# A change to a kernel

A Trainium2 kernel in Tile. Each change is traced through the code before it is run; then its result is given, and at the end why.

## The inputs

From the reference program:

~~~python
D_MODEL = 1024
BATCH = 1
SEQ = 512
DEPTH = 1
D_RNN = D_MODEL
N_RNN_BLOCKS = 16
RNN_BLOCK = D_RNN // N_RNN_BLOCKS
RNN_CONV_W = 4
RNN_CONV_LEFT = 2
RG_C = 8.0
N_DIR = 2
N_HEADS = 8
HEAD_DIM = 64
V_DIM = 2 * HEAD_DIM
ATTN_WIDTH = N_HEADS * V_DIM
QK_WIDTH = N_HEADS * 2 * HEAD_DIM
ROPE_DIM = HEAD_DIM // 4
ROPE_THETA = 500000.0
Q_BLOCK = 128
N_BRANCHES = 2
D_FF = 2816
FFN_CONV_W = 3
FFN_CONV_LEFT = 1
N_MOD = 6
NORM_EPS = 1e-6
IN_SIZES = (D_RNN, D_RNN, QK_WIDTH, QK_WIDTH, ATTN_WIDTH, N_BRANCHES * D_MODEL)
IN_COLS = sum(IN_SIZES)
IN_SPLITS = tuple(int(v) for v in np.cumsum(IN_SIZES)[:-1])
kernel_name = "hybrid_rglru_diffattn_convffn_encoder_block"
_first_inputs = setup_inputs
~~~

The reference program's inputs, by name, type and shape:

~~~text
x: float32 [1, 512, 1024]
c: float32 [1, 1024]
positions: int32 [1, 512]
w_ada: float32 [1, 1024, 6144]
b_ada: float32 [1, 6144]
norm1_g: float32 [1, 1024]
w_in: float32 [1, 1024, 7168]
conv_rnn_w: float32 [1, 4, 1024]
conv_rnn_b: float32 [1, 1024]
w_rg_a: float32 [1, 2, 16, 64, 64]
b_rg_a: float32 [1, 2, 1024]
w_rg_i: float32 [1, 2, 16, 64, 64]
b_rg_i: float32 [1, 2, 1024]
rg_lambda: float32 [1, 2, 1024]
w_rnn_o: float32 [1, 1024, 1024]
lam_q1: float32 [1, 64]
lam_k1: float32 [1, 64]
lam_q2: float32 [1, 64]
lam_k2: float32 [1, 64]
subln_g: float32 [1, 128]
w_attn_o: float32 [1, 1024, 1024]
w_out: float32 [1, 1024, 1024]
norm2_g: float32 [1, 1024]
w_up: float32 [1, 1024, 5632]
conv_ffn_w: float32 [1, 3, 5632]
conv_ffn_b: float32 [1, 5632]
w_down: float32 [1, 2816, 1024]
final_g: float32 [1024]
~~~

## The kernel

This version passes the check below. Parts that the changes do not touch are left out, as marked.

~~~python
import math
from collections import deque
from contextlib import ExitStack
import numpy as np
import concourse.bass as bass
import concourse.tile as tile
from concourse import mybir
F32 = mybir.dt.float32
F32R = mybir.dt.float32r
I32 = mybir.dt.int32
AF = mybir.ActivationFunctionType
ALU = mybir.AluOpType
AX = mybir.AxisListType
P = 128
D = 1024
S = 512
NK = D // P
HEADS = 8
DFF = 2816
NF = DFF // P
EPS = 1e-6
LAM_INIT = 0.8 - 0.6 * math.exp(0.0)
SLOTS = 74
LAG, LAGP = 2, 2
WARM = 6, 2, 4
ADAPS, ADAPS0 = 8, 21
ADA, ADA0, ADAN = 1, 5, 2
FILL = dict(first=48, gate=15, decay=24, scan=18)
STEP = 9, 9
HI, LO = 0, 1
POOL_LOW = tuple(range(31, 60, 3))
SOFT = 2, 2, 1
NORM = 2, 3
LAST = (5,) * 4 + (4,) * 4
UPN = 1
CONV = 2, 2, 2
TRIG = 50
GS = 1, 1, 0, 1
GQ, GK = 1, 0
GBA = tuple(range(8))
FETCH, AHEAD = 4, 2
VEC = {}
_n = 0
for _name, _w in (
    ("c", 8), ("b_ada", 48), ("norm1_g", 8), ("conv_rnn_w", 32), ("conv_rnn_b", 8),
    ("b_rg_a", 16), ("b_rg_i", 16), ("rg_lambda", 16), ("subln_g", 1), ("norm2_g", 8),
    ("conv_ffn_w", 132), ("conv_ffn_b", 44), ("final_g", 8), ("lam_q", 2), ("lam_k", 2),
):
    VEC[_name] = (_n, _w)
    _n += _w
NVEC = _n
CI, CS, CF = 0, 128, 192
NCONST = 194
def build(nc, tc, ctx, a, out, dbg=None):
    V, A, G, T = nc.vector, nc.scalar, nc.gpsimd, nc.tensor
    sub, add, mult = ALU.subtract, ALU.add, ALU.mult
    PSUM = bass.MemoryType.PSUM
    keep = ctx.enter_context(tc.tile_pool(name="keep", bufs=1))
    heap = ctx.enter_context(tc.tile_pool(name="heap", bufs=1))
    wraw = ctx.enter_context(tc.tile_pool(name="wraw", bufs=4))
    wsp = ctx.enter_context(tc.tile_pool(name="wsp", bufs=4))
    tiny = ctx.enter_context(tc.tile_pool(name="tiny", bufs=4))
    pmm = ctx.enter_context(tc.tile_pool(name="pmm", bufs=2, space=PSUM))
    pone = ctx.enter_context(tc.tile_pool(name="pone", bufs=1, space=PSUM))
    psc = ctx.enter_context(tc.tile_pool(name="psc", bufs=2, space=PSUM))
    ctx.enter_context(tc.manual_schedule())
    unused, slot_of = deque(range(SLOTS)), {}
    def H(name, dt=F32):
        n = unused.popleft()
        t = heap.tile([P, S], dt, tag=f"s{n}", name=name)
        slot_of[id(t)] = n, t
        return t
    def free(*tiles):
        for t in tiles:
            if isinstance(t, (list, tuple)):
                free(*t)
            else:
                unused.append(slot_of.pop(id(t))[0])
    def bank(name):
        return pmm.tile([P, S], F32, tag="mm", name=name)
    nbank = [0]
    def bank_any(name):
        nbank[0] += 1
        return bank(name) if nbank[0] % 2 else bank1(name, "pt" if nbank[0] % 4 else "po")
    def bank1(name, tag):
        return pone.tile([P, S], F32, tag=tag, name=name)
    def bank2(name):
        return psc.tile([P, 2, S], F32, tag="sc", name=name)
    def dump(name, ap):
        if dbg is not None and name in dbg:
            nc.sync.dma_start(dbg[name], ap)
    now, tasks = [0], []
    def advance(task):
        n = next(task[1], None)
        if n is None:
            tasks.remove(task)
        else:
            task[0] = now[0] + n
    def spawn(gen, delay=0):
        task = [now[0] + delay, gen]
        tasks.append(task)
        if not delay:
            advance(task)
    def tick(n=1):
        for _ in range(n):
            now[0] += 1
            for task in list(tasks):
                if task[0] <= now[0]:
                    advance(task)
    def until(ready):
        while not ready():
            assert tasks
            tick()
    def low(hi, src, lo, engine=V):
        engine.tensor_tensor(lo, src, hi.bitcast(F32), sub)
    def mm3(ps, w, x, start, stop):
        T.matmul(ps, w[0], x[0], start=start, stop=False)
        T.matmul(ps, w[0], x[1], start=False, stop=False)
        T.matmul(ps, w[1], x[0], start=False, stop=stop)
    on_vector = [False]
    specs, raws, split_, fetched, popped = [], deque(), deque(), [0], [0]
    def load(src, n):
        raw = wraw.tile([P, n], F32, tag="raw", name=f"raw{fetched[0]}")
        nc.sync.dma_start(raw, src)
        return raw
    def fetch(ahead):
        while fetched[0] < min(len(specs), popped[0] + ahead):
            raws.append((load(*specs[fetched[0]]), specs[fetched[0]][1], fetched[0]))
            fetched[0] += 1
    def split_next(delay, first, second):
        raw, n, i = raws.popleft()
        w = []
        split_.append(w)
        def task():
            yield first
            hi = wsp.tile([P, n], F32R, tag="whi", name=f"whi_{i}")
            lo = wsp.tile([P, n], F32R, tag="wlo", name=f"wlo_{i}")
            if on_vector[0]:
                V.tensor_copy(hi, raw)
            else:
                A.copy(hi, raw)
            yield second
            low(hi, raw, lo, G if i in POOL_LOW else V)
            w.extend((hi, lo))
        spawn(task(), delay)
    def block():
        if not split_:
            split_next(0, 1, 1)
        w = split_.popleft()
        until(lambda: w)
        popped[0] += 1
        fetch(FETCH)
        n = 0
        while raws and len(split_) < AHEAD:
            split_next(1 + 4 * n, HI, LO)
            n += 1
        return w
    jobs, finished = deque(), [0]
    def dense(src, x, name, done, nk=NK, bank=bank):
        blocks = [(k, min(8, nk - k)) for k in range(0, nk, 8)]
        specs.extend((src[:, k * P : (k + n) * P], n * P) for k, n in blocks)
        def emit():
            ps = None
            for k0, n in blocks:
                w = block()
                ps = ps or bank(name)
                for k in range(n):
                    hi = w[0][:, k * P : (k + 1) * P]
                    T.matmul(ps, hi, x[k0 + k][0], start=k0 + k == 0, stop=False)
                    T.matmul(ps, hi, x[k0 + k][1], start=False, stop=False)
                    yield 2
                for k in range(n):
                    lo = w[1][:, k * P : (k + 1) * P]
                    T.matmul(ps, lo, x[k0 + k][0], start=False, stop=k0 + k == nk - 1)
                    yield 1
            spawn(done(ps))
        jobs.append(emit)
    def values(src, x, name, done):
        specs.extend((src[:, c * 1024 : c * 1024 + 1024], 1024) for c in range(2))
        def emit():
            ps, w = {}, []
            for t, c in ((0, 0), (2, 0), (0, 1), (1, 0), (1, 1), (2, 1), (3, 0), (3, 1)):
                if c == len(w):
                    w.append(block())
                if t // 2 not in ps:
                    ps[t // 2] = bank(f"{name}{t}")
                o = ps[t // 2][:, (t % 2) * 256 : (t % 2) * 256 + 256]
                for k in range(4):
                    ww = [b[:, k * 256 : k * 256 + 256] for b in w[c]]
                    xs = [b[:, t * P : (t + 1) * P] for b in x[4 * c + k]]
                    mm3(o, xs, ww, c + k == 0, c + k == 4)
                    yield 1.5
                if t % 2 and c:
                    spawn(done(t // 2, ps[t // 2]))
        jobs.append(emit)
    def stream():
        while jobs:
            yield from jobs.popleft()()
            finished[0] += 1
            yield 0
    st, owed, limit = stream(), [0], [1e9]
    def run(n):
        while n > 0 and finished[0] < limit[0]:
            r = next(st)
            n -= r
            owed[0] += r
            while owed[0] >= 3:
                owed[0] -= 3
                tick()
    vec = keep.tile([P, NVEC], F32, name="vec")
    con = keep.tile([P, NCONST], F32, name="con")
    nc.scalar.dma_start(vec, a["vec"])
    x = []
    for k in range(NK):
        t = H(f"x{k}")
        nc.sync.dma_start(t, a["xT"][k])
        x.append(t)
    nc.scalar.dma_start(con, a["const"])
    ident = con[:, CI : CI + P]
    def v(name, j=0, n=1):
        return vec[:, VEC[name][0] + j : VEC[name][0] + j + n]
    ones = keep.tile([P, P], F32, name="ones")
    G.memset(ones, 1.0)
    mod = keep.tile([P, 6, NK], F32, name="mod")
    bada = v("b_ada", 0, 48).rearrange("p (t k) -> p t k", t=6)
    cact = keep.tile([P, NK], F32, name="cact")
    sums_ada = {}
    def ada(g, wait=0, gap=0):
        accs = H(f"ada{g}")
        acc = [accs[:, :256], accs[:, 256:]]
        raws = []
        for c in range(4):
            raws.append(H(f"adaw{g}{c}"))
            nc.sync.dma_start(raws[c], a["w_ada"][g][:, c * S : c * S + S])
        yield wait
        for c, raw in enumerate(raws):
            w = [raw[:, :256], raw[:, 256:]]
            s = [cact[:, 2 * c + i : 2 * c + i + 1] for i in range(2)]
            if c == 0:
                V.tensor_scalar(acc[0], w[0], s[0], None, mult)
                A.activation(acc[1], w[1], AF.Copy, scale=s[1])
            else:
                V.scalar_tensor_tensor(acc[0], w[0], s[0], acc[0], mult, add)
                if c < 3:
                    t = H(f"adat{g}{c}")
                    A.activation(t[:, :256], w[1], AF.Copy, scale=s[1])
                    G.tensor_tensor(acc[1], acc[1], t[:, :256], add)
                    free(t)
                else:
                    V.scalar_tensor_tensor(acc[0], w[1], s[1], acc[0], mult, add)
            free(raw)
            yield gap
        V.tensor_tensor(acc[0], acc[0], acc[1], add)
        sums_ada[g] = accs
    def now_ada(g):
        for _ in ada(g):
            pass
    def ada_end(*groups):
        ps = bank1(f"adaps{groups[0]}", "pt")
        for n, g in enumerate(groups):
            until(lambda: g in sums_ada)
            accs = sums_ada.pop(g)
            for j in range(2):
                o = ps[:, 2 * n + j : 2 * n + j + 1]
                T.matmul(o, accs[:, j * P : (j + 1) * P], ones[:, 0:1], start=True, stop=True)
            free(accs)
        g, n = groups[0], 2 * len(groups)
        if g < 8:
            o, b = mod[:, 0:2, g], bada[:, 0:2, g]
        else:
            f = slice(2 * g, 2 * g + n)
            o, b = mod.rearrange("p t k -> p (t k)")[:, f], v("b_ada", 2 * g, n)
        V.tensor_tensor(o, ps[:, :n], b, add)
    def inverse_rms(ss, n, r, q):
        A.activation(r, ss, AF.Abs_reciprocal_sqrt, scale=1.0 / n)
        newton(ss, n, r, q)
    def newton(ss, n, r, q):
        V.tensor_tensor(q, r, r, mult)
        V.scalar_tensor_tensor(q, q, -0.5 / n, ss, mult, mult)
        V.scalar_tensor_tensor(r, q, 1.5, r, add, mult)
    gl, ga, gb, qk, vs, yab, mg, act, val, xg, xc, parts, gws, sums, squared = ({} for _ in range(15))
    x2 = []
    convs = [0]
    MASK = [(i + 8) % 16 if i < 16 else i for i in range(32)]
    def kept(store, name, scalar=()):
        def done(m):
            def task(ps):
                store[m] = H(f"{name}{m}")
                if m in scalar:
                    A.copy(store[m], ps)
                else:
                    V.tensor_copy(store[m], ps)
                yield
            return task
        return done
    def value(g):
        def task(t, ps):
            hi, lo = H(f"vs{g}{t}h", F32R), H(f"vs{g}{t}l", F32R)
            A.copy(hi, ps)
            yield 1
            low(hi, ps, lo)
            vs[g, t] = [(u, u.rearrange("p (u f) -> p u f", u=2)) for u in (hi, lo)]
        return task
    def rotary(head, j):
        def task(ps):
            nm = f"{head}{j}"
            t, sh = H("rt" + nm), H("rs" + nm)
            V.stream_shuffle(sh, ps, MASK)
            while len(angles) < 3:
                yield 1
            V.tensor_tensor(t, ps, cosT[j], mult)
            G.tensor_tensor(sh, sh, sinT[j], mult)
            yield 2
            G.tensor_tensor(t, t, sh, add)
            yield 2
            own, other = (slice(0, 64), slice(64, 128)), (slice(64, 128), slice(0, 64))
            if j == 0:
                qs = [H(f"qs{head}{c}", F32R) for c in range(2)]
                for c in range(2):
                    A.copy(qs[c][own[c]], t[own[c]])
                yield 1
                for c in range(2):
                    (G if GQ else V).tensor_tensor(qs[c][other[c]], t[own[c]], qs[c][own[c]].bitcast(F32), sub)
                    yield 1
                qk[head] = [qs]
            else:
                kh = [H(f"kh{head}{c}", F32R) for c in range(2)]
                kl = [H(f"kl{head}{c}", F32R) for c in range(2)]
                for c in range(2):
                    A.copy(kh[c][own[c]], t[own[c]])
                yield 1
                for c in range(2):
                    nc.sync.dma_start(kh[c][other[c]].bitcast(F32), kh[c][own[c]].bitcast(F32))
                    (G if GK else V).tensor_tensor(kl[c][own[c]], t[own[c]], kh[c][own[c]].bitcast(F32), sub)
                    yield 2
                for c in range(2):
                    nc.sync.dma_start(kl[c][other[c]].bitcast(F32), kl[c][own[c]].bitcast(F32))
                while head not in qk:
                    yield 1
                qk[head] += [kh, kl]
            free(t, sh)
        return task
    def gated(m):
        def task(ps):
            V.tensor_tensor(ga[m], ps, ga[m], mult)
            yield
        return task
    def merged(m):
        def task(ps):
            V.tensor_tensor(gb[m], ps, gb[m], mult)
            V.tensor_tensor(gb[m], gb[m], ga[m], add)
            yield 1
            if m == 3:
                dump("mg", gb[m])
            hi, lo = H(f"mg{m}h", F32R), H(f"mg{m}l", F32R)
            A.copy(hi, gb[m])
            yield 1
            low(hi, gb[m], lo)
            free(ga[m], gb[m])
            mg[m] = hi, lo
        return task
    def residual(m, t, name, f=slice(0, S), scaled=False):
        def task(ps):
            if name == "ss2" and f.start == 0:
                x[m] = H(f"xx{m}")
                nc.sync.dma_start(x[m], a["xT"][m])
            V.scalar_tensor_tensor(x[m][:, f], ps[:, f], mod[:, t, m : m + 1], x[m][:, f], mult, add)
            if (name, m) not in sums:
                sums[name, m] = H(f"{name}{m}")
            sq = sums[name, m]
            yield 1
            A.activation(sq[:, f], x[m][:, f], AF.Square)
            if scaled:
                xg[m] = H(f"xg{m}")
                A.activation(xg[m], x[m], AF.Copy, scale=v("final_g", m))
            yield 1
            if m == 1:
                V.scalar_tensor_tensor(sums[name, 0][:, f], sq[:, f], D * EPS / P, sums[name, 0][:, f], add, add)
            elif 1 < m < NK - 1:
                (G if m < NK - 2 else V).tensor_tensor(sums[name, 0][:, f], sums[name, 0][:, f], sq[:, f], add)
            if 0 < m < NK - 1 and f.stop == S:
                free(sums.pop((name, m)))
            squared[name, m, f.start] = True
            if f.stop - f.start == S:
                squared[name, m, S // 2] = True
        return task
    def conv(ps, name, w, b, left, order):
        o = H(name)
        A.activation(o, ps, AF.Identity, bias=b, scale=w(left))
        yield 1
        for k in order:
            s = k - left
            to, of = (slice(-s, S), slice(0, S + s)) if s < 0 else (slice(0, S - s), slice(s, S))
            V.scalar_tensor_tensor(o[:, to], ps[:, of], w(k), o[:, to], mult, add)
        return o
    def conv_rnn():
        taps = 0, 1, 3
        def w(m, k):
            return v("conv_rnn_w", 8 * k + m)
        def spans(k):
            s = k - 2
            return (slice(-s, S), slice(0, S + s)) if s < 0 else (slice(0, S - s), slice(s, S))
        def first_tap(m):
            xc[m] = H(f"xc{m}")
            A.activation(xc[m], xr[m], AF.Identity, bias=v("conv_rnn_b", m), scale=w(m, 2))
# ... lines 406 to 432 left out
    def gate_operand(m):
        hi, lo = H(f"xs{m}h", F32R), H(f"xs{m}l", F32R)
        A.copy(hi, xc[m])
        yield 1
        low(hi, xc[m], lo, G if GS[2] and m > 1 else V)
        parts[m] = hi, lo
    def gate_weights(m):
        raw = H(f"gwr{m}")
        nc.sync.dma_start(raw, a["w_rg"][m])
        yield 8
        hi, lo = H(f"gw{m}h", F32R), H(f"gw{m}l", F32R)
        A.copy(hi, raw)
        yield 1
        low(hi, raw, lo, G if GS[3] else V)
        free(raw)
        gws[m] = hi, lo
    def ffn(f, j):
        def task(ps):
            m = f + NF * j
            w = lambda k: v("conv_ffn_w", 44 * k + m)
            t = yield from conv(ps, f"fc{f}{j}", w, v("conv_ffn_b", m), 1, (0, 2))
            if j == 0:
                val[f] = t
                return
            yield 1
            A.activation(t, t, AF.Silu)
            yield 1
            G.tensor_tensor(t, t, val[f], mult)
            yield 2
            hi, lo = H(f"ac{f}h", F32R), H(f"ac{f}l", F32R)
            A.copy(hi, t)
            yield 1
            low(hi, t, lo)
            if f == NF - 1:
                dump("act", t)
            free(t, val[f])
            act[f] = hi, lo
        return task
    def xr7(ps):
        xr.append(ps)
        yield
    def last_down():
        k0 = range(0, NF, 8)
        specs.extend((a["w_down"][NK - 1][:, k * P : min(k + 8, NF) * P], min(8, NF - k) * P) for k in k0)
    yr, rg = kept(gl, "gl"), kept(ga, "ga")
    h2, xr, h = [], [], []
    def jobs_of_head(j):
        dense(a["w_q"][j], h, f"pq{j}", rotary(j, 0))
        dense(a["w_k"][j], h, f"pk{j}", rotary(j, 1))
        if j % 2 == 0:
            values(a["w_v"][j // 2], h, f"v{j // 2}", value(j // 2))
    dense(a["w_xr7"], h, "xr7", xr7, bank=lambda name: bank1(name, "pt"))
    for c in "y0 y1 y2 g0 g1 y3 y4 g2 g3 y5 y6 g4 g5 y7 g6 g7".split():
        m = int(c[1])
        if c[0] == "y":
            dense(a["w_yr"][m], h, f"yr{m}", yr(m))
        else:
            dense(a["w_ga"][m], h, f"ga{m}", rg(m))
    jobs_of_head(0)
    for m in range(NK):
        dense(a["w_rnn_o"][m], yab, f"ro{m}", gated(m), bank=bank_any)
    for j in range(1, HEADS):
        jobs_of_head(j)
    keep_b = kept(gb, "gb", GBA)
    for m in range(NK):
        dense(a["w_gb"][m], h, f"gb{m}", keep_b(m))
    on = {}
    for m in range(NK):
        dense(a["w_attn_o"][m], on, f"ao{m}", merged(m), bank=bank_any)
    for m in range(NK - 2):
        dense(a["w_out"][m], mg, f"op{m}", residual(m, 2, "ss2"), bank=bank_any)
    for f in range(2, NF):
        for j in range(2):
            dense(a["w_up"][f + NF * j], h2, f"up{f}{j}", ffn(f, j), bank=bank_any)
    for m in range(NK - 1):
        dense(a["w_down"][m], act, f"dn{m}", residual(m, 5, "ss3", scaled=True), NF, bank=bank_any)
    last_down()
    sp = keep.tile([P, 16], F32, name="sp")
    nsp = keep.tile([P, 16], F32, name="nsp")
    lp = keep.tile([P, 2], F32, name="lp")
    nlam = keep.tile([P, 1], F32, name="nlam")
    def rates():
        y, z, q = (keep.tile([P, 16], F32, name=f"sp{i}") for i in range(3))
        lam = v("rg_lambda", 0, 16)
        V.tensor_tensor(lp, v("lam_q", 0, 2), v("lam_k", 0, 2), mult)
        ps = bank1("lamps", "po")
        T.matmul(ps[:, 0:2], ones, lp, start=True, stop=True)
        A.activation(y, lam, AF.Abs)
        A.activation(y, y, AF.Exp, scale=-1.0)
# ... lines 522 to 539 left out
    HALVES = (slice(0, 256), slice(256, 512))
    warm = keep.tile([P, 1], F32, name="warm")
    am = keep.tile([P, 2, NK], F32, name="am")
    def warm_up(n):
        for _ in range(n):
            T.matmul(xr[0], zeros[:, :P], zeros, start=True, stop=True)
    zeros = H("zeros", F32R)
    V.memset(zeros.bitcast(F32), 0.0)
    wide = [bank2(f"xrw{m}") for m in range(2)]
# ... lines 549 to 578 left out
    whi = wsp.tile([P, 7 * P], F32R, tag="whi", name="whi0")
    wlo = wsp.tile([P, 7 * P], F32R, tag="wlo", name="wlo0")
# ... lines 581 to 588 left out
    f0, f1 = HALVES
# ... lines 590 to 619 left out
    whi = wsp.tile([P, 7 * P], F32R, tag="whi", name="whi_1")
    A.copy(whi, w1)
    hf = {}
    def scaled_x(k):
        hf[k] = H(f"hf{k}")
        G.tensor_tensor(hf[k], x[k], rstd, mult)
        free(x[k])
    scaled_x(1)
    for k in range(NK):
# ... lines 629 to 633 left out
        for n, (i, j, m, f) in enumerate(passes):
# ... lines 635 to 652 left out
            if n == (ADAPS if k else ADAPS0) and k + 1 < NK:
# ... lines 654 to 659 left out
                wlo = wsp.tile([P, 7 * P], F32R, tag="wlo", name=f"wlo_{k + 1}")
                V.tensor_tensor(wlo, w1, whi.bitcast(F32), sub)
                following = whi, wlo
                if k + 2 < NK:
# ... lines 664 to 666 left out
                    whi = wsp.tile([P, 7 * P], F32R, tag="whi", name=f"whi_{k + 2}")
# ... lines 668 to 678 left out
    def turns():
        posi, ang, n1 = H("posi", I32), H("ang"), H("n1")
        nc.sync.dma_start(posi, a["positions"].broadcast_to([P, S]))
        yield 12
        V.tensor_copy(n1, posi)
        V.tensor_scalar(ang, n1, con[:, CF : CF + 1], None, mult)
        MAGIC = 12582912.0
        c1 = 6.28125
        c2 = float(np.float32(np.round((2 * math.pi - c1) * 2**21) / 2**21))
        c3 = float(np.float32(2 * math.pi - c1 - c2))
        pi_lo = float(np.nextafter(np.float32(math.pi), np.float32(0)))
        for o, turn, shift in ((sinT[1], 0.0, 0.0), (cosT[1], 0.25, 1.0)):
            n2 = o
            yield 4
            V.tensor_scalar(n1, ang, 1.0 / (2 * math.pi), turn, mult, add)
            V.tensor_scalar(n1, n1, MAGIC, MAGIC, add, sub)
            yield 4
            V.scalar_tensor_tensor(n2, n1, -c1, ang, mult, add)
            if shift:
                V.tensor_scalar(n2, n2, float(np.float32(math.pi / 2)), None, add)
            yield 4
            V.scalar_tensor_tensor(n2, n1, -c2, n2, mult, add)
            V.scalar_tensor_tensor(n2, n1, -c3, n2, mult, add)
            V.tensor_scalar(n2, n2, pi_lo, -pi_lo, ALU.min, ALU.max)
            angles.append(o)
        free(posi, ang, n1)
    def turned():
        until(lambda: len(angles) == 2)
        for o in angles:
            A.activation(o, o, AF.Sin)
        def signed():
            yield 3
            V.tensor_scalar(sinT[1], sinT[1], con[:, CF + 1 : CF + 2], None, mult)
            V.tensor_scalar(sinT[0], sinT[1], 0.125, None, mult)
            V.tensor_scalar(cosT[0], cosT[1], 0.125, None, mult)
            angles.append(0)
        spawn(signed())
        dump("cos", cosT[1])
    def gates(b):
        un = []
        def gate(m, d, pri, r, i):
            A.activation(r, pri[:, 0, :], AF.Sigmoid, bias=v("b_rg_a", 8 * d + m))
            A.activation(i, pri[:, 1, :], AF.Sigmoid, bias=v("b_rg_i", 8 * d + m))
            yield 2
            G.tensor_tensor(i, i, xc[m], mult)
            if d:
                free(xc[m])
        for m in (2 * b, 2 * b + 1):
            until(lambda: m in parts and m in gws)
            xs, gw = parts.pop(m), gws.pop(m)
            for d in range(2):
                if m == 0:
                    until(lambda: convs[0] >= (4, 6)[d])
                pri = bank2(f"pri{m}{d}")
                for i, j in ((0, d), (1, 2 + d)):
                    mm3(pri[:, i, :], [t[:, j * P : (j + 1) * P] for t in gw], xs, True, True)
                    tick()
                r, i = H(f"r{m}{d}"), H(f"i{m}{d}")
                spawn(gate(m, d, pri, r, i))
                un.append((m, d, r, i))
                run(FILL["gate"])
            free(xs, gw)
        for m in (2 * b - 4, 2 * b - 3):
            if m >= 0:
                until(lambda: m in ga)
                A.activation(ga[m], ga[m], AF.Sigmoid)
        return un
    def decays(un):
        r = []
        def decay(r_, dec, th):
            V.tensor_tensor(r_, dec, dec, mult)
            V.scalar_tensor_tensor(th, r_, 1.0, th, add, mult)
            yield
        for m, d, r_, i in un:
            c = 8 * d + m
            dec, th = H(f"dec{m}{d}"), H(f"th{m}{d}")
            A.activation(dec, r_, AF.Exp, scale=nsp[:, c : c + 1])
            A.activation(th, r_, AF.Tanh, scale=sp[:, c : c + 1])
            spawn(decay(r_, dec, th), 2)
            r.append((m, d, r_, i, dec, th))
            run(FILL["decay"] / 4)
        return r
    def scans(b, un):
        hd = {}
        def scan(m, d, r, i, dec, th):
            G.tensor_tensor(i, i, th, mult)
            yield 2
            if d == 0:
                V.tensor_tensor_scan(r, dec, i, 0.0, mult, add)
            else:
                V.tensor_tensor_scan(r[:, ::-1], dec[:, ::-1], i[:, ::-1], 0.0, mult, add)
            free(i, dec, th)
            hd[d] = r
            if d == 0:
                return
            other = hd[0]
            yield 1
            (G if GS[0] else V).tensor_tensor(r, r, other, add)
            free(other)
            if m == 3:
                dump("hr", r)
            yield 2 if GS[0] else 1
            V.tensor_tensor(r, r, gl[m], mult)
            free(gl[m])
            yield 1
            hi, lo = H(f"ya{m}h", F32R), H(f"ya{m}l", F32R)
            A.copy(hi, r)
            yield 2
            low(hi, r, lo, G if GS[1] else V)
            free(r)
            yab[m] = hi, lo
        for m in (2 * b, 2 * b + 1):
            until(lambda: m in gl)
            A.activation(gl[m], gl[m], AF.Gelu_apprx_tanh)
        for u in un:
            A.activation(u[5], u[5], AF.Sqrt)
            spawn(scan(*u), 1)
            run(FILL["scan"] / 4)
    spawn(turns(), TRIG)
    spawn(gate_weights(2), 20)
    spawn(gate_weights(3), 24)
    run(FILL["first"])
    un = gates(0)
    on_vector[0] = True
    for b in range(NK // 2):
        un = decays(un)
        for m in (2 * b + 2, 2 * b + 3):
            if m < NK:
                spawn(gate_operand(m), 2 * (m % 2))
        scans(b, un)
        if b == 1:
            turned()
        for m in (2 * b + 4, 2 * b + 5):
            if m < NK:
                spawn(gate_weights(m), 4 + 8 * (m % 2))
        if b + 1 < NK // 2:
            un = gates(b + 1)
    limit[0] = 1 + 16 + 3
    run(1e9)
    on_vector[0] = False
    for m in range(4, NK):
        A.activation(ga[m], ga[m], AF.Sigmoid)
    until(lambda: len(yab) == NK)
    for g in range(8, 16):
        limit[0] += 1
        spawn(ada(g, 8, 1))
        run(1e9)
    until(lambda: len(sums_ada) == 8)
    free([yab[m] for m in range(NK)])
    ada_end(*range(8, 16))
    dump("ma", ga[3])
    oT, wt, po, p = {}, {}, {}, {}
    def softmax(n, head, qt, sc):
        nm = f"{head}{qt}"
        mx = tiny.tile([P, 2], F32, tag="mx", name=f"mx{nm}")
        sm = tiny.tile([P, 2], F32, tag="sm", name=f"sm{nm}")
        V.tensor_reduce(mx, sc, AX.X, ALU.max, negate=True)
# ... lines 836 to 842 left out
        A.activation(e[0], e[0], AF.Copy, scale=sm[:, 0:1])
# ... lines 844 to 847 left out
    def scores(n, head, qt):
        until(lambda: len(qk.get(head, ())) == 3)
        qs, kh, kl = qk[head]
        sc = bank2(f"sc{head}{qt}")
        f = slice(qt * P, (qt + 1) * P)
        for c in range(2):
            T.matmul(sc[:, c, :], qs[c][:, f], kh[c], start=True, stop=False)
            T.matmul(sc[:, c, :], qs[c][:, f], kl[c], start=False, stop=True)
        tick()
        spawn(softmax(n, head, qt, sc))
        if qt == 3:
            free(qk.pop(head))
    def transposed(n, head, qt):
        until(lambda: n in p)
        if qt % 2 == 0:
            wt[head, qt // 2] = [[H(f"wt{n}{head}{qt}{i}", F32R) for i in range(2)] for n in "hl"]
        w = wt[head, qt // 2]
        pt = bank1(f"pt{head}{qt}", "pt")
        src = p.pop(n)
        for k in range(4):
            T.transpose(pt[:, k * P : (k + 1) * P], src[:, k * P : (k + 1) * P], ident)
        free(src)
        f = slice((qt % 2) * P, (qt % 2) * P + P)
        pt = pt.rearrange("p (i u q) -> p i u q", i=2, u=2)
        both = [[t[i].rearrange("p (u q) -> p u q", u=2)[:, :, f] for t in w] for i in range(2)]
        def parted():
            for i in range(2):
                A.copy(both[i][0], pt[:, i])
            yield 1
            for i in range(2):
                low(both[i][0], pt[:, i], both[i][1])
            if qt % 2:
                w.append(True)
        spawn(parted())
    def product(head, half):
        w = wt.pop((head, half))
        until(lambda: len(w) == 3 and (head // 2, 1) in vs)
# ... lines 885 to 895 left out
        if half == 1 or head == HEADS - 1:
            g = f if head == HEADS - 1 else slice(0, S)
            A.copy(oT[head][:, g], po[head][:, g])
        if half == 1:
            if head == 3:
                dump("o", oT[head])
            if head % 2 == 1:
                free([[t for t, _ in vs[head // 2, i]] for i in range(2)])
    squares, heads = {}, range(HEADS)
    def square(j, f):
        sq = H(f"osq{j}{f.start}")
        sqs = [H(f"osqs{j}{f.start}{i}", F32R) for i in "hl"]
        A.activation(sq[:, f], oT[j][:, f], AF.Square)
        A.copy(sqs[0][:, f], sq[:, f])
        yield 2
        V.scalar_tensor_tensor(sqs[1][:, f], sq[:, f], EPS, sqs[0][:, f].bitcast(F32), add, sub)
        free(sq)
        for g in HALVES:
            if f.start <= g.start and g.stop <= f.stop:
                squares[j, g.start] = sqs
    def head_sums(i, js):
        f = HALVES[i]
        for j in js:
            until(lambda: (j, f.start) in squares)
            sqs = squares[j, f.start]
            for c in range(2):
                w = sel[:, 8 * j : 8 * j + 8]
                T.matmul(ssh[:8, i, :256], w, sqs[c][:, f], start=j + c == 0, stop=j + c == HEADS)
            if i or j == HEADS - 1:
                free(sqs)
    def head_rows(i):
        f = HALVES[i]
        inverse_rms(ssh[:8, i, :256], P, rh[:8, f], rhq[:8, f])
        yield 3
        A.copy(rhs[0][:8, f], rh[:8, f])
        yield 1
        V.tensor_tensor(rhs[1][:8, f], rh[:8, f], rhs[0][:8, f].bitcast(F32), sub)
        rows.append(i)
    def normal(j, rb, f):
        if j not in ons:
            ons[j] = H(f"on{j}h", F32R), H(f"on{j}l", F32R)
        V.scalar_tensor_tensor(oT[j][:, f], oT[j][:, f], gsub, rb, mult, mult)
        yield 1
        A.copy(ons[j][0][:, f], oT[j][:, f])
        yield 1
        low(ons[j][0][:, f], oT[j][:, f], ons[j][1][:, f], G if j % 2 else V)
        if f.start:
            free(oT[j])
            on[j] = ons[j]
    rows, ons = [], {}
    def head_norms(i, n):
        f = HALVES[i]
        until(lambda: i in rows)
        for j in heads:
            if j % 4 == 0:
                wide = bank2(f"rb{i}{j}")
            rb = wide[:, j % 2, (j % 4 // 2) * 256 : (j % 4 // 2) * 256 + 256]
            for c in range(2):
                T.matmul(rb, selb[j // 4][:, (j % 4) * P : (j % 4) * P + P], rhs[c][:, f], start=c == 0, stop=c == 1)
            spawn(normal(j, rb, f))
            run(n)
    limit[0] += 7 * 2 + 3 + 8
    steps = [(head, qt) for head in range(HEADS) for qt in range(4)]
    for n in range(len(steps) + LAG + LAGP):
        if n < len(steps):
            scores(n, *steps[n])
        if n == len(steps) - 2:
            gsub = keep.tile([P, 1], F32, name="gsub")
            V.tensor_scalar(gsub, v("subln_g"), 1.0 - LAM_INIT, None, mult)
            sel = H("sel", F32R)
            A.copy(sel[:, : HEADS * HEADS], con[:, CS : CS + HEADS * HEADS])
            selb, selr = [H(f"selb{i}", F32R) for i in range(2)], [H(f"selr{i}") for i in range(2)]
            for i in range(2):
# ... lines 969 to 971 left out
            for t in rhs:
                G.memset(t.bitcast(F32), 0.0)
        if n == len(steps):
            for i in range(2):
                A.copy(selb[i], selr[i])
            free(selr)
            for j in range(HEADS - 1):
                spawn(square(j, slice(0, S)), 1 + 3 * j)
        run(STEP[0] if n < len(steps) else LAST[2 * (n - len(steps))])
        if 0 <= n - LAG < len(steps):
            transposed(n - LAG, *steps[n - LAG])
        if 0 <= n - LAG - LAGP and steps[n - LAG - LAGP][1] % 2 == 1:
            head, qt = steps[n - LAG - LAGP]
            product(head, qt // 2)
            if head == HEADS - 1:
                spawn(square(head, HALVES[qt // 2]), 1)
        if n == len(steps) + 2:
            ssh = bank2("ssh")
            head_sums(0, heads)
            spawn(head_rows(0))
        run(STEP[1] if n < len(steps) else LAST[2 * (n - len(steps)) + 1])
    head_sums(1, heads)
    spawn(head_rows(1))
    head_norms(0, NORM[0])
    head_norms(1, NORM[1])
    run(1e9)
    until(lambda: len(on) == HEADS)
    for m in range(NK):
        A.activation(gb[m], gb[m], AF.Sigmoid)
    free(h, sel, selb, rh, rhq, rhs, cosT, sinT)
    for g in range(16, 20):
        limit[0] += 1
        spawn(ada(g, 8, 1))
        run(1e9)
    limit[0] += 4
    run(1e9)
    until(lambda: len(sums_ada) == 4 and len(mg) == NK)
    free([on[j] for j in range(HEADS)])
    ada_end(*range(16, 20))
    def norm_sum(name, f):
        ss = bank1(f"{name}{f.start}", "po")
        n = f.stop - f.start
        T.matmul(ss[:, :n], ones, sums[name, 0][:, f], start=True, stop=False)
        T.matmul(ss[:, :n], ones, sums[name, NK - 1][:, f], start=False, stop=True)
        return ss[:, :n]
    def in_heap(src, name, r):
        raw = [H(f"{name}r{c}") for c in range(2)]
        for c in range(2):
            nc.sync.dma_start(raw[c], src[:, c * S : c * S + S])
        yield 8
        for c in range(2):
            hi, lo = H(f"{name}{c}h", F32R), H(f"{name}{c}l", F32R)
            A.copy(hi, raw[c])
            yield 2
            low(hi, raw[c], lo)
            free(raw[c])
            r.append((hi, lo))
            yield 2
    def part(r, k):
        f = slice(k % 4 * P, k % 4 * P + P)
        return [t[:, f] for t in r[k // 4]]
    V.scalar_tensor_tensor(am[:, 1, :], mod[:, 4, :], 1.0, v("norm2_g", 0, 8), add, mult)
    wo, wu = [[], []], [[], [], [], []]
    for i in range(2):
        spawn(in_heap(a["w_out"][NK - 2 + i], f"wo{i}", wo[i]), 8 + 8 * i)
    for i, m in enumerate((0, NF, 1, NF + 1)):
        spawn(in_heap(a["w_up"][m], f"wu{i}", wu[i]), 24 + 8 * i)
    limit[0] += NK - 2
    run(1e9)
    po = bank2("op67")
    h2 += [[H(f"h2{k}{i}", F32R) for i in "hl"] for k in range(NK)]
    done2 = {}
    def normed(f, ss):
        n = f.stop - f.start
        rstd, q = H(f"rn2{f.start}"), H(f"qn2{f.start}")
        inverse_rms(ss, D, rstd[:, :n], q[:, :n])
        free(q)
        yield 3
        t = {}
        for k in range(NK + 2):
            if k < NK:
                t[k] = H(f"h2f{k}{f.start}")
                (G if k % 3 == 2 else V).tensor_tensor(t[k][:, :n], x[k][:, f], rstd[:, :n], mult)
            if 1 <= k <= NK:
                u = t[k - 1][:, :n]
                A.activation(u, u, AF.Identity, bias=mod[:, 3, k - 1 : k], scale=am[:, 1, k - 1 : k])
                A.copy(h2[k - 1][0][:, f], u)
            if k >= 2:
                low(h2[k - 2][0][:, f], t[k - 2][:, :n], h2[k - 2][1][:, f])
                free(t[k - 2])
                done2[f.start, k - 2] = True
            yield 1
        free(rstd)
    def half(i, f):
        until(lambda: len(wo[i]) == 2)
        for k in range(NK):
            mm3(po[:, i, f], part(wo[i], k), [u[:, f] for u in mg[k]], k == 0, k == NK - 1)
            if k % 2:
                tick()
        spawn(residual(NK - 2 + i, 2, "ss2", f)(po[:, i, :]))
    half(0, f0)
    half(1, f0)
    half(0, f1)
    until(lambda: ("ss2", 7, f0.start) in squared)
    spawn(normed(f0, norm_sum("ss2", f0)))
    half(1, f1)
    free(wo, [mg[k] for k in range(NK)])
    pu = [bank2(f"up{i}") for i in range(2)]
    for f in HALVES:
        for k in range(NK):
            until(lambda: (f.start, k) in done2)
            for i in range(4):
                until(lambda: len(wu[i]) == 2)
                mm3(pu[i // 2][:, i % 2, f], part(wu[i], k), [u[:, f] for u in h2[k]], k == 0, k == NK - 1)
                if i % 2:
                    tick()
            if (f.start, k) == (0, UPN):
                until(lambda: ("ss2", 7, f1.start) in squared)
                spawn(normed(f1, norm_sum("ss2", f1)))
    free(wu, [sums.pop(("ss2", m)) for m in (0, NK - 1)])
    dump("x1", x[3])
    for i in range(4):
        spawn(ffn(i // 2, i % 2)(pu[i // 2][:, i % 2, :]), 3 * i)
    for g in range(20, 24):
        limit[0] += 2
        spawn(ada(g, 8, 1))
        run(1e9)
    limit[0] += 2 * (NF - 2) - 8
    run(1e9)
    until(lambda: len(act) == NF and len(sums_ada) == 4)
    ada_end(*range(20, 24))
    free(h2)
    limit[0] += NK - 1
    run(1e9)
    m = NK - 1
    xg[m] = H(f"xg{m}")
    wd, pd = [], bank2("dn7")
    for i, f in enumerate(HALVES):
        for k in range(NF):
            if k // 8 == len(wd):
                wd.append(block())
            w = [t[:, (k % 8) * P : (k % 8) * P + P] for t in wd[k // 8]]
            mm3(pd[:, i, f], w, [u[:, f] for u in act[k]], k == 0, k == NF - 1)
            if k % 2:
                tick()
        V.scalar_tensor_tensor(x[m][:, f], pd[:, i, f], mod[:, 5, m : m + 1], x[m][:, f], mult, add)
        if i == 0:
            sums["ss3", m] = H(f"ss3{m}")
        A.activation(sums["ss3", m][:, f], x[m][:, f], AF.Square)
        until(lambda: ("ss3", m - 1, f1.start) in squared)
        A.activation(xg[m][:, f], x[m][:, f], AF.Copy, scale=v("final_g", m))
        r, q = H(f"rn3{i}"), H(f"qn3{i}")
        inverse_rms(norm_sum("ss3", f), D, r[:, :256], q[:, :256])
        for j in range(NK):
            (G if j % 3 == 2 else V).tensor_tensor(xg[j][:, f], xg[j][:, f], r[:, :256], mult)
            (nc.sync, nc.scalar)[j % 2].dma_start(out[j][:, f], xg[j][:, f])
def layouts(inputs):
    f = {k: np.asarray(b) for k, b in inputs.items()}
    def tiles(w, n=P, n0=0, count=NK):
        w = w[:, n0 : n0 + n * count].reshape(-1, P, count, n)
        return np.ascontiguousarray(w.transpose(2, 1, 0, 3)).reshape(count, P, -1)
# ... lines 1133 to 1137 left out
    r["w_xr7"] = tiles(w, P, 7 * P, 1)[0]
    for i, n in enumerate(("w_yr", "w_q", "w_k")):
        r[n] = tiles(w, P, D * (i + 1))
    r["w_v"] = tiles(w, 256, 4 * D, 4)
    r["w_ga"], r["w_gb"] = tiles(w, P, 5 * D), tiles(w, P, 6 * D)
    w = f["w_ada"][0]
    first = np.concatenate([w[:, :D].reshape(D, NK, P), w[:, D : 2 * D].reshape(D, NK, P)], 2).reshape(D, 2 * D)
    r["w_ada"] = np.concatenate([tiles(first, 256), tiles(w, 256, 2 * D, 16)])
    for n in ("w_rnn_o", "w_attn_o", "w_out", "w_down"):
        r[n] = tiles(f[n][0])
    r["w_up"] = tiles(f["w_up"][0], P, 0, 2 * NF)
    rg = np.zeros((NK, P, 4, P), np.float32)
    for j, n in enumerate(("w_rg_a", "w_rg_i")):
        b = f[n][0].reshape(2, NK, 2, 64, 64)
        for e in range(2):
            s = slice(64 * e, 64 * e + 64)
            rg[:, s, 2 * j : 2 * j + 2, s] = b[:, :, e].transpose(1, 2, 0, 3)
    r["w_rg"] = rg.reshape(NK, P, 4 * P)
    cols = []
    for n, (_, width) in VEC.items():
# ... lines 1158 to 1161 left out
        else:
            t = f[n].reshape(width, P)
        cols.append(t.T)
    r["vec"] = np.ascontiguousarray(np.concatenate(cols, 1))
    con = np.zeros((P, NCONST), np.float32)
# ... lines 1167 to 1179 left out
def program(arrays, dbg=None):
    import concourse.bacc as bacc
    nc = bacc.Bacc("TRN2", target_bir_lowering=False, num_devices=1)
    a = {
        n: nc.dram_tensor(f"in_{n}", b.shape, mybir.dt.from_np(b.dtype), kind="ExternalInput").ap()
        for n, b in arrays.items()
    }
    out = nc.dram_tensor("out_0_dram", (NK, P, S), F32, kind="ExternalOutput").ap()
    d = None
    if dbg:
        d = {n: nc.dram_tensor(f"dbg_{n}", (P, S), F32, kind="ExternalOutput").ap() for n in dbg}
    with tile.TileContext(nc) as tc, ExitStack() as ctx:
        build(nc, tc, ctx, a, out, d)
    return nc
def kernel(**inputs):
    from concourse.bass_utils import run_bass_kernel_spmd
    arrays = layouts(inputs)
    nc = program(arrays)
    r = run_bass_kernel_spmd(nc, [{f"in_{n}": b for n, b in arrays.items()}], core_ids=[0])
    return np.ascontiguousarray(r.results[0]["out_0_dram"].reshape(D, S).T)[None]
~~~

## The check

Each version is built for the chip and then run in the instruction-level simulator with its race detector on. The run must end, and the outputs must be finite and agree with the reference within bounds. A version can fail by a data race, a semaphore race, a deadlock, NaN or inf, wrong values, a read of memory that it has not written, or a refusal by the build. The simulator fills memory that was never written with NaN and refuses most reads of bytes that still belong to an earlier tile. Tile gives a tile its slot at its first write; tiles of one tag take their slots in the order in which the code first writes them, while other ready work may be reordered; a deadlock over slots is found when the kernel is built.

## Change 1, to the kernel above

~~~diff
--- before.py
+++ after.py
@@ -33,6 +33,10 @@
 NORM = 2, 3
 LAST = (5,) * 4 + (4,) * 4
 UPN = 1
+WO, WU, SSK = 8, 20, 4
+ORDER = "y0 y1 y2 g0 g1 y3 y4 g2 g3 y5 y6 g4 g5 y7 g6 g7 q0 k0 v0"
+ORDER2 = "q1 k1 q2 k2 v1 q3 k3 q4 k4 v2 q5 k5 q6 k6 v3 q7 k7"
+DEC, SCAN = 2, (1, 2, 1)
 CONV = 2, 2, 2
 TRIG = 50
 GS = 1, 1, 0, 1
@@ -165,6 +169,8 @@
                 w = block()
                 ps = ps or bank(name)
                 for k in range(n):
+                    if isinstance(x, dict):
+                        until(lambda: k0 + k in x)
                     hi = w[0][:, k * P : (k + 1) * P]
                     T.matmul(ps, hi, x[k0 + k][0], start=k0 + k == 0, stop=False)
                     T.matmul(ps, hi, x[k0 + k][1], start=False, stop=False)
@@ -256,7 +262,7 @@
         for _ in ada(g):
             pass
     def ada_end(*groups):
-        ps = bank1(f"adaps{groups[0]}", "pt")
+        ps = bank1(f"adaps{groups[0]}", "pt") if len(groups) == 1 else bank2(f"adaps{groups[0]}")[:, 0, :]
         for n, g in enumerate(groups):
             until(lambda: g in sums_ada)
             accs = sums_ada.pop(g)
@@ -279,7 +285,7 @@
         V.scalar_tensor_tensor(q, q, -0.5 / n, ss, mult, mult)
         V.scalar_tensor_tensor(r, q, 1.5, r, add, mult)
     gl, ga, gb, qk, vs, yab, mg, act, val, xg, xc, parts, gws, sums, squared = ({} for _ in range(15))
-    x2 = []
+    sig = []
     convs = [0]
     MASK = [(i + 8) % 16 if i < 16 else i for i in range(32)]
     def kept(store, name, scalar=()):
@@ -347,6 +353,8 @@
         return task
     def merged(m):
         def task(ps):
+            while m not in sig:
+                yield 1
             V.tensor_tensor(gb[m], ps, gb[m], mult)
             V.tensor_tensor(gb[m], gb[m], ga[m], add)
             yield 1
@@ -476,23 +484,25 @@
         specs.extend((a["w_down"][NK - 1][:, k * P : min(k + 8, NF) * P], min(8, NF - k) * P) for k in k0)
     yr, rg = kept(gl, "gl"), kept(ga, "ga")
     h2, xr, h = [], [], []
-    def jobs_of_head(j):
-        dense(a["w_q"][j], h, f"pq{j}", rotary(j, 0))
-        dense(a["w_k"][j], h, f"pk{j}", rotary(j, 1))
-        if j % 2 == 0:
-            values(a["w_v"][j // 2], h, f"v{j // 2}", value(j // 2))
+    def job(c):
+        j = int(c[1])
+        if c[0] == "y":
+            dense(a["w_yr"][j], h, f"yr{j}", yr(j))
+        if c[0] == "g":
+            dense(a["w_ga"][j], h, f"ga{j}", rg(j))
+        if c[0] == "q":
+            dense(a["w_q"][j], h, f"pq{j}", rotary(j, 0))
+        if c[0] == "k":
+            dense(a["w_k"][j], h, f"pk{j}", rotary(j, 1))
+        if c[0] == "v":
+            values(a["w_v"][j], h, f"v{j}", value(j))
     dense(a["w_xr7"], h, "xr7", xr7, bank=lambda name: bank1(name, "pt"))
-    for c in "y0 y1 y2 g0 g1 y3 y4 g2 g3 y5 y6 g4 g5 y7 g6 g7".split():
-        m = int(c[1])
-        if c[0] == "y":
-            dense(a["w_yr"][m], h, f"yr{m}", yr(m))
-        else:
-            dense(a["w_ga"][m], h, f"ga{m}", rg(m))
-    jobs_of_head(0)
+    for c in ORDER.split():
+        job(c)
     for m in range(NK):
         dense(a["w_rnn_o"][m], yab, f"ro{m}", gated(m), bank=bank_any)
-    for j in range(1, HEADS):
-        jobs_of_head(j)
+    for c in ORDER2.split():
+        job(c)
     keep_b = kept(gb, "gb", GBA)
     for m in range(NK):
         dense(a["w_gb"][m], h, f"gb{m}", keep_b(m))
@@ -754,7 +764,7 @@
             dec, th = H(f"dec{m}{d}"), H(f"th{m}{d}")
             A.activation(dec, r_, AF.Exp, scale=nsp[:, c : c + 1])
             A.activation(th, r_, AF.Tanh, scale=sp[:, c : c + 1])
-            spawn(decay(r_, dec, th), 2)
+            spawn(decay(r_, dec, th), DEC)
             r.append((m, d, r_, i, dec, th))
             run(FILL["decay"] / 4)
         return r
@@ -762,7 +772,7 @@
         hd = {}
         def scan(m, d, r, i, dec, th):
             G.tensor_tensor(i, i, th, mult)
-            yield 2
+            yield SCAN[1]
             if d == 0:
                 V.tensor_tensor_scan(r, dec, i, 0.0, mult, add)
             else:
@@ -772,7 +782,7 @@
             if d == 0:
                 return
             other = hd[0]
-            yield 1
+            yield SCAN[2]
             (G if GS[0] else V).tensor_tensor(r, r, other, add)
             free(other)
             if m == 3:
@@ -792,7 +802,7 @@
             A.activation(gl[m], gl[m], AF.Gelu_apprx_tanh)
         for u in un:
             A.activation(u[5], u[5], AF.Sqrt)
-            spawn(scan(*u), 1)
+            spawn(scan(*u), SCAN[0])
             run(FILL["scan"] / 4)
     spawn(turns(), TRIG)
     spawn(gate_weights(2), 20)
@@ -818,7 +828,6 @@
     on_vector[0] = False
     for m in range(4, NK):
         A.activation(ga[m], ga[m], AF.Sigmoid)
-    until(lambda: len(yab) == NK)
     for g in range(8, 16):
         limit[0] += 1
         spawn(ada(g, 8, 1))
@@ -947,9 +956,7 @@
         f = HALVES[i]
         until(lambda: i in rows)
         for j in heads:
-            if j % 4 == 0:
-                wide = bank2(f"rb{i}{j}")
-            rb = wide[:, j % 2, (j % 4 // 2) * 256 : (j % 4 // 2) * 256 + 256]
+            rb = bank1(f"rb{i}{j}", "pt" if j % 2 else "po")[:, :256]
             for c in range(2):
                 T.matmul(rb, selb[j // 4][:, (j % 4) * P : (j % 4) * P + P], rhs[c][:, f], start=c == 0, stop=c == 1)
             spawn(normal(j, rb, f))
@@ -995,9 +1002,14 @@
     head_norms(0, NORM[0])
     head_norms(1, NORM[1])
     run(1e9)
+    def sigmoids():
+        for m in range(NK):
+            A.activation(gb[m], gb[m], AF.Sigmoid)
+            sig.append(m)
+            yield 1
+    spawn(sigmoids(), 4)
+    run(12)
     until(lambda: len(on) == HEADS)
-    for m in range(NK):
-        A.activation(gb[m], gb[m], AF.Sigmoid)
     free(h, sel, selb, rh, rhq, rhs, cosT, sinT)
     for g in range(16, 20):
         limit[0] += 1
@@ -1005,9 +1017,6 @@
         run(1e9)
     limit[0] += 4
     run(1e9)
-    until(lambda: len(sums_ada) == 4 and len(mg) == NK)
-    free([on[j] for j in range(HEADS)])
-    ada_end(*range(16, 20))
     def norm_sum(name, f):
         ss = bank1(f"{name}{f.start}", "po")
         n = f.stop - f.start
@@ -1030,15 +1039,19 @@
     def part(r, k):
         f = slice(k % 4 * P, k % 4 * P + P)
         return [t[:, f] for t in r[k // 4]]
-    V.scalar_tensor_tensor(am[:, 1, :], mod[:, 4, :], 1.0, v("norm2_g", 0, 8), add, mult)
     wo, wu = [[], []], [[], [], [], []]
     for i in range(2):
-        spawn(in_heap(a["w_out"][NK - 2 + i], f"wo{i}", wo[i]), 8 + 8 * i)
+        spawn(in_heap(a["w_out"][NK - 2 + i], f"wo{i}", wo[i]), WO + 8 * i)
     for i, m in enumerate((0, NF, 1, NF + 1)):
-        spawn(in_heap(a["w_up"][m], f"wu{i}", wu[i]), 24 + 8 * i)
+        spawn(in_heap(a["w_up"][m], f"wu{i}", wu[i]), WU + 8 * i)
     limit[0] += NK - 2
+    run(30)
+    free([on[j] for j in heads])
+    ada_end(*range(16, 20))
+    V.scalar_tensor_tensor(am[:, 1, :], mod[:, 4, :], 1.0, v("norm2_g", 0, 8), add, mult)
+    A.activation(warm, ones[:, 0:1], AF.Abs_reciprocal_sqrt)
     run(1e9)
-    po = bank2("op67")
+    po = [bank(f"op{m}") for m in (6, 7)]
     h2 += [[H(f"h2{k}{i}", F32R) for i in "hl"] for k in range(NK)]
     done2 = {}
     def normed(f, ss):
@@ -1062,18 +1075,21 @@
                 done2[f.start, k - 2] = True
             yield 1
         free(rstd)
-    def half(i, f):
+    def half(i, f, between=None):
         until(lambda: len(wo[i]) == 2)
         for k in range(NK):
-            mm3(po[:, i, f], part(wo[i], k), [u[:, f] for u in mg[k]], k == 0, k == NK - 1)
+            if k == SSK and between:
+                between()
+            mm3(po[i][:, f], part(wo[i], k), [u[:, f] for u in mg[k]], k == 0, k == NK - 1)
             if k % 2:
                 tick()
-        spawn(residual(NK - 2 + i, 2, "ss2", f)(po[:, i, :]))
+        spawn(residual(NK - 2 + i, 2, "ss2", f)(po[i]))
+    def first_norm():
+        until(lambda: ("ss2", 7, f0.start) in squared)
+        spawn(normed(f0, norm_sum("ss2", f0)))
     half(0, f0)
     half(1, f0)
-    half(0, f1)
-    until(lambda: ("ss2", 7, f0.start) in squared)
-    spawn(normed(f0, norm_sum("ss2", f0)))
+    half(0, f1, first_norm)
     half(1, f1)
     free(wo, [mg[k] for k in range(NK)])
     pu = [bank2(f"up{i}") for i in range(2)]
@@ -1098,23 +1114,24 @@
         run(1e9)
     limit[0] += 2 * (NF - 2) - 8
     run(1e9)
-    until(lambda: len(act) == NF and len(sums_ada) == 4)
+    limit[0] += NK - 1
+    run(30)
     ada_end(*range(20, 24))
+    until(lambda: len(act) == NF)
     free(h2)
-    limit[0] += NK - 1
     run(1e9)
     m = NK - 1
     xg[m] = H(f"xg{m}")
-    wd, pd = [], bank2("dn7")
+    wd, pd = [], [bank("dn70"), bank("dn71")]
     for i, f in enumerate(HALVES):
         for k in range(NF):
             if k // 8 == len(wd):
                 wd.append(block())
             w = [t[:, (k % 8) * P : (k % 8) * P + P] for t in wd[k // 8]]
-            mm3(pd[:, i, f], w, [u[:, f] for u in act[k]], k == 0, k == NF - 1)
+            mm3(pd[i][:, f], w, [u[:, f] for u in act[k]], k == 0, k == NF - 1)
             if k % 2:
                 tick()
-        V.scalar_tensor_tensor(x[m][:, f], pd[:, i, f], mod[:, 5, m : m + 1], x[m][:, f], mult, add)
+        V.scalar_tensor_tensor(x[m][:, f], pd[i][:, f], mod[:, 5, m : m + 1], x[m][:, f], mult, add)
         if i == 0:
             sums["ss3", m] = H(f"ss3{m}")
         A.activation(sums["ss3", m][:, f], x[m][:, f], AF.Square)
~~~

### Trace

1. Hunks in order.
 - Constants: WO, WU, SSK, ORDER, ORDER2, DEC, SCAN.
 - `dense`: an `until` before each matmul pair when x is a dict (yab, on, mg, act).
 - `ada_end`: several groups use a "sc" bank instead of "pt".
 - `x2` becomes `sig`; `merged` polls `sig`.
 - Jobs are built from strings.
 - decay and scan delays become named.
 - `until(len(yab) == NK)` goes.
 - `head_norms`: rb in "pt"/"po", 256 columns.
 - Sigmoids of gb become a task.
 - The barrier on mg and `sums_ada` goes; the free of `on`, `ada_end(16..19)` and `am` move into the op jobs; `warm` is rewritten.
 - op6/op7 and dn7 move from "sc" to two "mm" banks.
 - `first_norm` runs inside `half(0, f1)`.
 - `ada_end(20..23)` moves 30 units into dn0.

2. Job order. ORDER ends "q0 k0 v0": xr7 + 16 + 3 = 20, equal to `limit[0] = 1 + 16 + 3`. ORDER2 has 14 q/k and 3 v, 17, in the old sequence (q2 k2 v1, and so on). The limits 20, +8, +25 still land on rnn_o7 and gb7. DEC = 2 and SCAN = (1, 2, 1) equal the old literals. Closed.

3. Can `until` inside `emit` re-enter a running generator? `run` calls `next(st)`; inside it `until` calls `tick`, which advances tasks only. No printed task calls `run` or `until`, and `block()` already used `until` there. The lambda uses k0 + k at once, so late binding is harmless. `assert tasks` needs a live task: yab comes from `scan`, mg from `merged`, act from `ffn`, each spawned earlier and unfinished while its key is missing. Closed.

4. Removed yab barrier. Readers of yab are the rnn_o matmuls, which now wait key by key; `yab[m] = hi, lo` follows the emission of both writes. `free([yab[m] ...])` comes after eight limit increments and eight `run(1e9)`, so all uses are emitted. `gated` reads ga[m], whose sigmoids stand above.
 Slots: could `ada(8)` meet an empty `unused`? Pessimistic state: the last scans barely begun. h 16, ga 8, yab for m 0..5 12, qk of head 0 6, vs 4, cos/sin 4, gl 2, and about 13 for the four r/i/dec/th groups: 65. `ada` adds accs and 4 raws, 70, below 74. The scans release i, dec and th within three ticks, while `ada` waits 8 before its temporary. Some residue of left-out tiles such as `zeros` cannot be counted exactly; it fits with a few.

5. `ada_end` in "sc". Only `ps[:, :n]` is written and read, n = 16 or 8; every column is one start/stop matmul. For 8..15 the gates' pri tiles have been read; for 16..19 ssh has been read in `head_rows`; for 20..23 the pu tiles were read by `conv`, emitted long before. V reads one PSUM operand. Legal.

6. rb in "pt"/"po". j = 0 po, 1 pt, 2 po. The reader `V.scalar_tensor_tensor(oT..., rb, ...)` is in the first step of `normal`, and `spawn` with delay 0 runs it at once, so the reader of j precedes the first write of j + 2. Earlier holders: `parted` and the oT copies, all emitted since `until(lambda: i in rows)` comes after square of head 7, hence after its product. Interleaved gb jobs use `bank`, tag "mm". V waits on PE matmuls already queued and PE waits on V reads already queued: no cycle.

7. Sigmoids. All 53 jobs are done before, so `run(12)` finds finished equal to limit and does nothing. Does anything read gb unsigmoided? `merged` loops `while m not in sig: yield 1`. sig[0] comes 4 ticks after the spawn and sig[7] at 11; ao0 alone takes 24 units, 8 ticks. merged(0) at tick 8 or later finds 0..4 done; merged(1) at 16 finds all. gb[m] exists since `kept` stores it in its first step. No bank is held up.

8. op0 before the old barrier. Residual uses mod[:, 2, m]: flat columns 16..23, written by `ada_end(8..15)` (columns 16..31). Good. `am` needs t = 4, columns 32..39, written by `ada_end(16..19)` just before; its readers are in `normed`, later. `free(on)` follows ao7's emission, because ao jobs reached the limit before. op0 waits for mg[k] key by key. Is `ada_end` safe without the sums barrier? It has its own `until(lambda: g in sums_ada)`. `warm` is a [P, 1] keep tile rewritten from ones, legal on ScalarE.

9. Slots there: on 16 + mg 16 + 4 accs, with a few xx/ss2 and one wo load within about 10 ticks: near 50. Later peak: mg 16, wo 8, wu 16, x 8, h2 16 = 64; ss2 of 0, 6, 7 makes 67; rn2 68; three h2f 71; a raw still in split +1. 72 is below 74. The previous order reached the same set, with `normed(f0)` alive before `free(wo, mg)`. WU = 20 makes the raws end earlier. Holds.

10. op6/op7 in "mm", two slots. First writes: half(0, f0) op6, half(1, f0) op7, in creation order. Earlier mm holders' residual reads are emitted in the first step. No other "mm" tile is opened before up jobs of f ≥ 2, after the last residual read of op6/op7. half(0, f1) begins with start=True in op6's bank: the Trainium skill's PSUM page says this clears bits of the whole bank, not data; the f0 group was closed, so its sums stay. V's read of f0 against PE's write of f1 in one bank is serialized by Tile's bank tracking.

11. `first_norm` at k = 4 inside half(0, f1). It waits for ("ss2", 7, 0), set two ticks into residual 7 f0. By then `sums["ss2", 0]` has m = 1..6 added for f0, since residual 6 f0 was spawned earlier and runs first. norm_sum writes "po", a different bank from op6, so the open group keeps its bits. Its last bank_any holder was read. `normed` reads x[k][:, f0] for 6 and 7, both already updated; f1 is untouched. Its `inverse_rms` read is emitted before the second norm_sum takes "po". Closed.

12. dn0 before ada_end(20..23). Residual dn0 reads mod[:, 5, m], columns 40..47. Does run(30) finish dn0? It has 22 × 3 = 66 units; 24 go to the first block and 6 to the second, so no. The `ada_end` write precedes residual 0. Act waits: k = 0..10 only within those 30 units; then `until(len(act) == NF)`. free(h2) follows the last up job. No H call is added while h2 is held, so act 44 + h2 16 + x 8 is no worse.

13. dn7 in mm: dn70 columns f0, dn71 columns f1; the reader uses `pd[i][:, f]`, matching. Prior mm tiles' residual reads are emitted. norm_sum uses "po".

14. `x2` and `jobs_of_head`: no printed line reads them. Left-out lines (such as conv_rnn and product) cannot be checked.

15. Weighing. No fault followed through. The riskiest new access is dn0's residual reading mod[:, 5, :] and, beside it, the heap count at the yab hand-over. The first is closed by `run(30)` being under 66 units; the second by a count of about 70 of 74. The forecast is that the version passes.

Verdict before the run: it passes the check (chance of passing: 82 in 100).

### Result

The version passed the check.

## Why change 1 passed

A near version deadlocked:

~~~text
DeadlockException: Deadlock detected!
Tile adaps16_5533 (needed by I-5534, InstMatmult from kernel.py::268) is waiting for a slot of tag 'pt' of pool 'pone' (bufs=1); all of that tag's slots are held by op1_5522.
Tile raw72_5624 (needed by I-5625, InstDMACopy from kernel.py::125) is waiting for a slot of tag 'raw' of pool 'wraw' (bufs=4); all of that tag's slots are held by raw68_5440, raw69_5477, raw70_5520, raw71_5575.
If the tiles on a line above must be live at the same time, raise bufs= for their tag or give some of them another tag.
  line 1203, in kernel: nc = program(arrays)
  line 1197, in program: with tile.TileContext(nc) as tc, ExitStack() as ctx:
~~~

From that version to this one (the hunks that bear on the fault; 9 others are left out):

~~~diff
--- before.py
+++ after.py
@@ -260,5 +263,5 @@
             pass
     def ada_end(*groups):
-        ps = bank1(f"adaps{groups[0]}", "pt")
+        ps = bank1(f"adaps{groups[0]}", "pt") if len(groups) == 1 else bank2(f"adaps{groups[0]}")[:, 0, :]
         for n, g in enumerate(groups):
             until(lambda: g in sums_ada)
~~~

The riskiest place is `run(30)` followed by `ada_end(*range(16, 20))`. Each op job is 8·2 + 8·1 = 24 units, so 30 units emit op0 and three of op1's eight high-part pairs. op1's accumulation is then still open. op1 is the 18th `bank_any` call (8 rnn_o, 8 attn_o, op0, op1); 18 is even and `nbank[0] % 4` is 2, so it sits in tag "pt", which has one slot.

In the near version `ps = bank1(f"adaps{groups[0]}", "pt")` asks for that same slot. op1 gives it up only after its remaining matmuls and the `residual` read, all emitted later; the `adaps16` matmul stands ahead of them on TensorE. The message names this pair: adaps16_5533 waits for "pt", held by op1_5522. The raw72 line is likely downstream: the `wraw` slots wait for splits and matmuls behind the stuck one.

Here `else bank2(f"adaps{groups[0]}")[:, 0, :]` takes tag "sc", whose earlier tenants have every read emitted by then. The kernel before the change kept "pt" safely because `ada_end(*range(16, 20))` ran with no job half emitted. The deciding rule, from the message and the code: under `manual_schedule`, where each engine keeps the written order, the next tenant of a tag's one slot must not be first written ahead of work on the same engine that its holder still needs.

On a chip. No chip run of this version is shown, and a pass in the simulator leaves that open.

The trace in hindsight. The forecast was right. Step 5 decided this place: it checked that the "sc" tenants had been read. It never asked what "pt" would have held; the trace does not say that `run(30)` leaves op1 open, and step 15 ranked dn0 and the heap as riskiest instead.

Step 9 is false at "near 50": the holdings it lists are 16 + 16 + 4, plus xx0, ss20 and two wo raws at ten ticks, 40. Its later items add up to 72, but they are not all live at once: the last wu raw and the ss2 tile of 6 are freed before three h2f are live, so the peak there is 70.

Step 4's 65 rests on "about 13" and on left-out tiles, so it was partly a guess; the build's success settles that the slots suffice. The pass also settles the `sig` polling and the key-by-key waits as far as the simulator shows.

To carry over. When a call that opens a PSUM tile is moved between partial runs of a job stream, count the units to find which job is half emitted, work out its bank tag, and check that the new tile does not need that one slot.
